# A change to a kernel

A Trainium2 kernel in raw Bass. Each change is traced through the code before it is run; then its result is given, and at the end why.

## The inputs

From the reference program:

~~~python
D_MODEL = 1024
BATCH = 1
SEQ = 1024
DEPTH = 1
DEC_BATCH = 8
DEC_SEQ = 4
PAST_LEN = 1024
PAGE_SIZE = 128
D_MIX = D_MODEL
MLA_HEADS = 8
QK_NOPE_DIM = 64
QK_ROPE_DIM = 32
QK_HEAD_DIM = QK_NOPE_DIM + QK_ROPE_DIM
V_HEAD_DIM = 64
Q_LORA_RANK = 256
KV_LORA_RANK = 128
MLA_WIDTH = MLA_HEADS * V_HEAD_DIM
RET_HEADS = 8
RET_DK = 64
RET_DV = 64
RET_WIDTH = RET_HEADS * RET_DV
RET_CHUNK = 128
ROPE_THETA = 10000.0
QUERY_BLOCK = 128
IN_SIZES = (Q_LORA_RANK, KV_LORA_RANK, QK_ROPE_DIM, RET_HEADS * RET_DK, RET_HEADS * RET_DK, RET_HEADS * RET_DV, RET_WIDTH)
D_IN = sum(IN_SIZES)
PEER_KEYS = 128
PEER_EXPERTS = PEER_KEYS * PEER_KEYS
PEER_HEADS = 8
PEER_QDIM = 256
PEER_TOPK = 16
PEER_BLOCK = 256
EPS = 1e-6
kernel_name = "hymba_mla_retnet_peer_step"
_drawn_inputs = setup_inputs
def setup_inputs(seed: int = 0) -> dict:
    key = jax.random.key(seed)
    ks = jax.random.split(key, 24)
    n_pages = PAST_LEN // PAGE_SIZE
    n_used = DEC_BATCH * n_pages
    n_pool = n_used + n_used // 4
    def nrm(k, shape, scale):
        return jax.random.normal(k, shape, jnp.float32) * scale
    def gain(k, shape):
        return 1.0 + 0.02 * jax.random.normal(k, shape, jnp.float32)
    page_table = jax.random.permutation(ks[0], n_pool)[:n_used].reshape(DEC_BATCH, n_pages).astype(jnp.int32)
    return {
        'x_prompt': nrm(ks[1], (BATCH, SEQ, D_MODEL), 1.0),
        'x_sample': nrm(ks[2], (DEC_BATCH, DEC_SEQ, D_MODEL), 1.0),
        'cache_kv_latent': nrm(ks[3], (DEPTH, n_pool, PAGE_SIZE, KV_LORA_RANK), 1.0),
        'cache_k_rope': nrm(ks[4], (DEPTH, n_pool, PAGE_SIZE, QK_ROPE_DIM), 1.0),
        'state_ret': nrm(ks[5], (DEPTH, DEC_BATCH, RET_HEADS, RET_DK, RET_DV), 0.5),
        'page_table': page_table,
        'attn_norm_w': gain(ks[6], (DEPTH, D_MODEL)),
        'w_in': nrm(ks[7], (DEPTH, D_MODEL, D_IN), D_MODEL ** -0.5),
        'q_a_norm_w': gain(ks[8], (DEPTH, Q_LORA_RANK)),
        'w_uq': nrm(ks[9], (DEPTH, Q_LORA_RANK, MLA_HEADS * QK_HEAD_DIM), Q_LORA_RANK ** -0.5),
        'q_norm_w': gain(ks[10], (DEPTH, QK_HEAD_DIM)),
        'kv_a_norm_w': gain(ks[11], (DEPTH, KV_LORA_RANK)),
        'w_ukv': nrm(ks[12], (DEPTH, KV_LORA_RANK, MLA_HEADS * (QK_NOPE_DIM + V_HEAD_DIM)), KV_LORA_RANK ** -0.5),
        'k_norm_w': gain(ks[13], (DEPTH, QK_HEAD_DIM)),
        'ret_norm_w': gain(ks[14], (DEPTH, RET_WIDTH)),
        'w_o': nrm(ks[15], (DEPTH, D_MIX, D_MODEL), D_MIX ** -0.5),
        'ffn_norm_w': gain(ks[16], (DEPTH, D_MODEL)),
        'w_peer_q': nrm(ks[17], (DEPTH, D_MODEL, PEER_HEADS * PEER_QDIM), D_MODEL ** -0.5),
        'peer_sub_keys1': nrm(ks[18], (DEPTH, PEER_KEYS, PEER_QDIM // 2), (PEER_QDIM // 2) ** -0.5),
        'peer_sub_keys2': nrm(ks[19], (DEPTH, PEER_KEYS, PEER_QDIM // 2), (PEER_QDIM // 2) ** -0.5),
        'peer_u': nrm(ks[20], (DEPTH, PEER_EXPERTS, D_MODEL), D_MODEL ** -0.5),
        'peer_v': nrm(ks[21], (DEPTH, PEER_EXPERTS, D_MODEL), 0.3),
    }
def setup_inputs(seed=0):
    import zlib
    import numpy as np
    out = dict(_drawn_inputs(seed))
    spreads = {}
    factors = {'q_a_norm_w': 8.0,
     'q_norm_w': 7.205,
     'k_norm_w': 8.0,
     'ret_norm_w': 3.692,
     'ffn_norm_w': 2.708}
    for name, (base, spread) in spreads.items():
        noise = np.random.default_rng([zlib.crc32(name.encode()), seed]).standard_normal(out[name].shape)
        drawn = base * np.exp(spread * noise) if base else spread * noise
        out[name] = __import__('jax').numpy.asarray(drawn.astype(out[name].dtype))
    for name, factor in factors.items():
        out[name] = (out[name] * factor).astype(out[name].dtype)
    return out
~~~

## The kernel

This version passes the check below. Parts that the changes do not touch are left out, as marked.

~~~python
from contextlib import ExitStack
import concourse.bass as bass
from concourse import mybir
ALU = mybir.AluOpType
ACT = mybir.ActivationFunctionType
F32 = mybir.dt.float32
I32 = mybir.dt.int32
U32 = mybir.dt.uint32
AX_X = mybir.AxisListType.X
P = 128
D = 1024
DC = D // P
TILES = 8
ST = 32
SEQS, STEPS = 8, 4
PAGES = 8
H = 8
NOPE, ROPE = 64, 32
QK = NOPE + ROPE
QR, KVR = 256, 128
# ... lines 21 to 28 stand in the diff
PQ_0 = O_0 + N_O
# ... lines 30 to 35 left out
SCALE = QK ** -0.5
LOWEST = -3.0e38
class Steps:
    def __init__(self, eng, sem):
        self.eng, self.sem, self.n, self.last = eng, sem, 0, None
    def done(self, instruction):
        instruction.then_inc(self.sem, 1)
        self.n += 1
        self.last = (self.sem, self.n)
    def raises(self, instruction, sem, value):
        instruction.then_inc(sem, 1)
        self.last = (sem, value)
    def wait(self, behind=0):
        if self.last is None:
            return
        sem, value = self.last
        if behind:
            assert sem is self.sem
# ... lines 54 to 62 left out
        self.n, self.last = 0, None
# ... lines 64 to 71 left out
PIECE_AT = {tw: i for i, tw in enumerate(piece_order())}
def piece_homes():
    homes, uses, last, turn = {}, {}, {}, 0
# ... lines 75 to 117 left out
def over(ap, axis, shape):
# ... lines 119 to 128 stand in the diff
        mix_rows = nc.dram_tensor("mix_rows", (ST, D), F32).ap()
        pair_rows = nc.dram_tensor("pair_rows", (P, D), F32).ap()
        def sb(name, shape, dt=F32):
            return ctx.enter_context(nc.sbuf_tensor(name, shape, dt))
        def sem(name):
            return ctx.enter_context(nc.semaphore(name))
        ps = ctx.enter_context(nc.psum_tensor("ps", [P, 8, 512], F32))
        acc = ps[:, 0:2, :]
        def bank(i, n=P, w=512):
            return ps[0:n, 2 + i, 0:w]
        ident = sb("ident", [P, P])
# ... lines 140 to 162 left out
        kT = sb("kT", [P, H, D])
# ... lines 164 to 173 left out
        ms8 = sb("ms8", [P, 16])
# ... lines 175 to 180 left out
        top_c = sb("top_c", [P, K], U32)
        ab = sb("ab", [P, 2, K], U32)
# ... lines 183 to 190 stand in the diff
        junk_lat = arena[:, 3840:4096]
# ... lines 192 to 210 left out
        cand = arena[:, 1280:1536]
# ... lines 212 to 236 stand in the diff
            return piece_of(t, N_IN)[:, 0:2 * 768].rearrange("p (c n) -> p c n", c=2)
# ... lines 238 to 255 left out
        BATCH = 4
# ... lines 257 to 260 left out
        QT = spare_v[:, 0:256].rearrange("p (b h s) -> p b h s", b=SEQS, h=H)
        QPC = spare_v[:, 256:512]
# ... lines 263 to 302 left out
        QPT = h_cur[:, :].rearrange("p (q b h s) -> p q b h s", q=4, b=SEQS, h=H)
# ... lines 304 to 308 left out
        ss_k = arena[:, 3456:3744].rearrange("p (b c) -> p b c", b=BATCH)
# ... lines 310 to 316 stand in the diff
        const_in = sem("const_in")
# ... lines 318 to 324 stand in the diff
        squares = sem("squares")
# ... lines 326 to 366 left out
        gate_in = sem("gate_in")
# ... lines 368 to 379 stand in the diff
        sample_spread_ps = sem("sample_spread_ps")
        xn_spread = sem("xn_spread")
        y_ready = sem("y_ready")
        y_stored = sem("y_stored")
# ... lines 384 to 401 left out
# ... lines 402 to 408 stand in the diff
# ... lines 409 to 438 left out
# ... lines 439 to 445 stand in the diff
# ... lines 446 to 451 left out
# ... lines 452 to 458 stand in the diff
            bounds = []
            for t in range(TILES + 1):
                at = (t - 1) * SLOTS + sum(sum(two) for two in PEER[TURN_OVER:])
# ... lines 462 to 464 left out
                else:
                    sizes, before, after = LAST, [], []
# ... lines 467 to 473 stand in the diff
                self.stretch, self.bounds, self.step, self.at = stretch, sites(), 0, 0
            def __call__(self):
                upto = self.bounds[self.step]
                self.step += 1
                if upto > self.at:
                    self.stretch(self.at, upto)
# ... lines 480 to 487 stand in the diff
# ... lines 488 to 500 left out
            def load_piece(t, w):
# ... lines 502 to 505 left out
                if held:
                    sp.wait_ge(piece_done, PIECE_AT[held] + 1)
# ... lines 508 to 516 left out
            def front(t):
# ... lines 518 to 547 left out
                if t not in B_TILES:
                    sp.wait_ge(scores_ready, H * (t + 1))
                    sp.dma_start(table[:], ffn_w.partition_broadcast(P)).then_inc(ffn_in, 16)
# ... lines 551 to 564 left out
            def load_guest(g):
                sp.wait_ge(dot_done, (g - 2) * SLOTS)
# ... lines 567 to 570 left out
            def load_pair(t):
                sp.wait_ge(piece_done, PIECE_AT[t - 1, PIECES - 1] + 1)
                sp.wait_ge(pair_out, 32 * (GUESTS.index(t) + 1))
                sp.dma_start(pair_r, pair_rows).then_inc(pair_in, 16)
# ... lines 575 to 586 stand in the diff
# ... lines 587 to 591 left out
                for j in range(PAGES):
                    sp.dma_start(page(b, j), cache_latent[bass.ds(page_no(b, j), 1)].rearrange("o p c -> (o p) c")).then_inc(latents_in[b % BATCH], 16)
            def load_raw(b):
                if b >= BATCH:
                    sp.wait_ge(raw_taken, BATCH)
                for j in range(PAGES):
                    sp.dma_start(raw_rows[b % BATCH][:, j * ROPE:(j + 1) * ROPE],
                                 cache_rope[bass.ds(page_no(b, j), 1)].rearrange("o p c -> (o p) c")).then_inc(raw_in[b // 2], 16)
# ... lines 600 to 604 left out
            def load_sample(i):
                if i == 0:
                    for dst, src in ((x_s, x_sample), (rope_s[0:ST], rope_rows[TILES * P:TILES * P + ST, :]), (wkT, w_ukT),
# ... lines 608 to 610 left out
                        sp.dma_start(dst, src).then_inc(s_const_in, 16)
# ... lines 612 to 629 left out
            for dst, src in ((ident, eye), (attn_wc, attn_w)):
                sp.dma_start(dst[:], src).then_inc(first_in, 16)
            for w in range(2):
                load_piece(0, w)
            for dst, src in ((kva_wb, kva_w.partition_broadcast(P)), (qa_wc, qa_w),
# ... lines 635 to 641 stand in the diff
            for w in range(O_0, PIECES):
                load_piece(TILES, w)
                if w == O_0 + 3:
                    store_y(TILES - 2)
# ... lines 646 to 652 stand in the diff
            sp.wait_ge(s_mix_out, 16 * 2)
            sp.wait_ge(pair_out, 32 * len(HOSTS))
# ... lines 655 to 726 stand in the diff
# ... lines 727 to 740 left out
            def sample_piece(w):
# ... lines 742 to 749 left out
                mm.then_inc(piece_done, 1)
# ... lines 751 to 1125 left out
            def spread_sample():
                pe.wait_ge(sample_f, 1)
                pe.matmul(ps[:, 4, 0:P], spread[:], mix[0:ST, 0:P], start=True, stop=True)
                pe.matmul(ps[:, 4, P:2 * P], spread[:], gates[0:ST, 0], start=True, stop=True)
# ... lines 1130 to 1181 stand in the diff
                if scale is None:
                    src = bank(1).rearrange("p (c q) -> p c q", c=4)[:, :, 0:n]
                    own.raises(act.activation(xT[:, 4:8, 0:n], src, ACT.Copy), xT_b, turn_no(t, j))
                else:
                    for c in range(4):
                        ins = act.activation(xT[:, 4 + c, 0:n], bank(1, P, c * P + n)[:, c * P:], ACT.Copy, scale=scale[:, 4 + c:5 + c])
# ... lines 1188 to 1194 left out
            def norm_in(t, n):
                if t == TILES:
                    act.wait_ge(s_const_in, 16 * 9)
                else:
                    act.wait_ge(tile_in, 48 * (t + 1))
                    if t >= 3:
                        act.wait_ge(y_stored, 16 * (t - 2))
# ... lines 1202 to 1298 left out
            def attention(t, s):
# ... lines 1300 to 1304 left out
                if 1 <= s <= H:
# ... lines 1306 to 1311 left out
                    if t < 4:
                        ins = act.activation(probT[:, h % 2, 0:(t + 1) * P], bank(2, P, (t + 1) * P), ACT.Copy)
                    else:
                        ins = act.activation(probT[:, h % 2, 512:(t + 1) * P], bank(3, P, (t - 3) * P), ACT.Copy)
# ... lines 1316 to 1323 left out
            def peer(t, s, n):
                if s < H:
                    act.wait_ge(piece_done, PIECE_AT[t, PQ_0 + s] + 1)
# ... lines 1327 to 1329 left out
                    dst = pq[:, s % 2, :].rearrange("p (j q) -> p j q", j=2)[:, :, 0:n]
                    own.raises(act.activation(dst, src, ACT.Copy), pq_ready, H * t + s + 1)
            def copy_keys(t, s, n):
                if s >= 1:
                    h = s - 1
                    act.wait_ge(keys_ps, H * t + h + 1)
                    if h >= 2:
# ... lines 1337 to 1345 stand in the diff
                slots()
# ... lines 1347 to 1352 left out
                for s in range(H + 1):
                    if s == 4 and following:
                        norm_in(t + 1, following)
# ... lines 1356 to 1364 stand in the diff
                lat_squares(t, n)
                slots()
# ... lines 1367 to 1373 stand in the diff
                turned_copy(t, 0, n, attn_wc)
# ... lines 1375 to 1377 left out
                for w in range(1, N_IN, 2):
# ... lines 1379 to 1385 stand in the diff
                        take_sample_pieces(w // 2)
# ... lines 1387 to 1391 left out
            def prompt_front(t, slots):
# ... lines 1393 to 1407 left out
# ... lines 1408 to 1415 stand in the diff
                    act.wait_ge(sT_ps, b - 1)
                own.wait()
                to = cT[b // BATCH][b % 2]
# ... lines 1419 to 1481 left out
# ... lines 1482 to 1488 stand in the diff
                own.raises(act.activation(xn[:, 0, 512:1024], bank(1), ACT.Copy), xn_spread, 1)
# ... lines 1490 to 1502 stand in the diff
            own = Steps(dve, vec)
            def do(instruction_of, *args, behind=0, **kwargs):
                own.wait(behind)
                own.done(instruction_of(*args, **kwargs))
            def do_signal(sem_, value, instruction_of, *args, behind=0, **kwargs):
                own.wait(behind)
                own.raises(instruction_of(*args, **kwargs), sem_, value)
            def root(n, w, at=(root_x, root_y, root_t)):
                x, y, z = (a[0:n, 0:w] for a in at)
                do(dve.tensor_scalar, y.bitcast(I32), x.bitcast(I32), 1, None, ALU.logical_shift_right)
                do(dve.tensor_scalar, y.bitcast(I32), y.bitcast(I32), -1.0, float(0x5f3759df), ALU.mult, ALU.add)
                for _ in range(3):
# ... lines 1515 to 1555 stand in the diff
                if scale is None:
                    do_signal(xT_a, turn_no(t, j), dve.tensor_copy, dst, src)
                else:
                    do_signal(xT_a, turn_no(t, j), dve.tensor_tensor, dst, src, over(scale[:, 0:4], 2, [P, 4, n]), ALU.mult)
            def norm_in(t, n):
                dve.wait_ge(squares, square_no(t, 1))
                at = of_s(t, 1, 0)
# ... lines 1563 to 1573 left out
            def rotate(dst, src, cos, sin, tmp, shape, signal=None):
                half = shape[-1] // 2
# ... lines 1576 to 1736 left out
            def peer(t, h, n, slots):
# ... lines 1738 to 1749 left out
                for j in range(2):
                    do(dve.tensor_reduce, e12[0:n, j], hot[0:n, j], AX_X, ALU.add, behind=1)
# ... lines 1752 to 1776 stand in the diff
# ... lines 1777 to 1780 left out
# ... lines 1781 to 1787 stand in the diff
                        if t + 1 == S_TILE:
                            norm_in(TILES, ST)
                    if 1 <= s <= here:
# ... lines 1791 to 1797 stand in the diff
# ... lines 1798 to 1808 left out
                if t == S_TILE:
                    dve.wait_ge(s_turned, 1)
                    do_signal(s_xT, 1, dve.tensor_tensor, xT_s, ps[:, 5, 0:DC * ST].rearrange("p (c t) -> p c t", c=DC),
# ... lines 1812 to 1818 stand in the diff
                slots()
# ... lines 1820 to 1830 stand in the diff
# ... lines 1831 to 1841 left out
            def prompt_front(t, slots):
# ... lines 1843 to 1860 left out
# ... lines 1861 to 1868 stand in the diff
# ... lines 1869 to 1887 left out
                for a in range(2):
                    src = bank(2 + a, P, 128).rearrange("p (r b s) -> p b r s", r=4, b=SEQS)
                    dst = QT.rearrange("p b (r a) s -> p a b r s", a=2)[:, a]
# ... lines 1891 to 1991 left out
            def sample_batch(i, slots):
# ... lines 1993 to 2016 left out
                if i == 1:
                    dve.wait_ge(piece_done, PIECE_AT[t, N_IN + 1] + 1)
                    do_signal(s_mla_taken, 1, dve.tensor_copy, mla_s, bank(0, ST))
                slots()
            def sample_mixer(slots):
# ... lines 2022 to 2034 left out
# ... lines 2035 to 2043 stand in the diff
            do_signal(R_ready, 1, dve.memset, R[:], 0.0)
            dve.wait_ge(first_in, 32)
# ... lines 2046 to 2049 left out
            sample_rest(slots)
# ... lines 2051 to 2057 stand in the diff
    def rope(pos, width):
        half = width // 2
# ... lines 2060 to 2085 left out
    out = dict(
        rope_rows=rope_rows, rope_pages=rope_pages, mask_rows=mask_rows, mask_new=mask_new,
        decay_in=inner(P).transpose(1, 0, 2), decay_cross=np.exp(lg[None] * (i[:, None] + 1)),
        decay_k=np.exp(lg[None] * (P - 1 - i[:, None])) * f(0.125), decay_state=pairs(np.exp(lg * P)),
# ... lines 2090 to 2097 stand in the diff
def kernel(x_prompt, x_sample, cache_kv_latent, cache_k_rope, state_ret, page_table, attn_norm_w, w_in,
# ... lines 2099 to 2117 left out
    ins = dict(
# ... lines 2119 to 2123 left out
        q_w=np.asarray(q_norm_w)[0], kva_w=np.asarray(kv_a_norm_w)[0],
# ... lines 2125 to 2131 stand in the diff
                R_prompt=(H, 64, 64), lat_sample=(ST, KVR), pe_sample=(ST, ROPE), R_sample=(SEQS, H, 64, 64))
# ... lines 2133 to 2145 left out
~~~

## The check

Each version is built for the chip and then run in the instruction-level simulator with its race detector on. The run must end, and the outputs must be finite and agree with the reference within bounds. A version can fail by a data race, a semaphore race, a deadlock, NaN or inf, wrong values, a read of memory that it has not written, or a refusal by the build. The simulator fills memory that was never written with NaN and refuses most reads of bytes that still belong to an earlier tile. The race detector takes semaphore waits and drains, with what follows from them, as order. Queue order serves between TensorE's matmuls and transposes, except in the row-tile case below; on another engine it does not order a compute instruction's write after an earlier compute instruction's read, whatever the distance. It also counts as data races, when nothing orders them, two engines on one PSUM bank and 32-partition quadrant, reads included; two matmuls from different row tiles of one tiling mode into one bank and quadrant; and two Pool instructions in which different Q7 cores both read or both write the same 16 partitions, the cores being counted from each operand's start partition. A wait on an engine's compute instruction covers its earlier compute instructions. Most reads of SBUF or PSUM bytes last written under another tensor's name are refused, padding included.

## Change 1, to the kernel above

~~~diff
--- before.py
+++ after.py
@@ -21,8 +21,9 @@
 LAT = QR + KVR + ROPE
 K = 16
 SLOTS = H * K
-GROUPS, GS = 4, 32
-U_RING, V_RING = 8, 9
+GS = 32
+RING, DIAGS = 9, 5
+GELU_LAG, SUM_LAG = 2, 3
 PIECE = 256
 N_IN, N_LAT, N_O, N_PQ = 10, 2, 4, 8
 O_0 = N_IN + N_LAT
@@ -119,10 +120,10 @@
     return ap.unsqueeze(axis).to_broadcast(shape)
 def hybrid_decoder_step(nc, x_prompt, x_sample, cache_latent, cache_rope, state, page_table,
                         attn_w, weights, qa_w, q_w, kva_w, w_ukT, k_w, ret_w,
-                        ffn_w, keys1T, keys2T, up_rows, down_rows,
+                        ffn_w, keys1T, keys2T, expert_rows,
                         rope_rows, rope_pages, mask_rows, mask_new, decay_in, decay_cross, decay_k,
                         decay_state, s_decay_in, s_decay_cross, s_decay_k, s_decay_state, s_same,
-                        eye, place_rows, place_new, spread_new,
+                        eye, stack_new, spread_new,
                         y_prompt, y_sample, lat_prompt, pe_prompt, R_prompt, lat_sample, pe_sample,
                         R_sample):
     with ExitStack() as ctx:
@@ -183,8 +184,7 @@
         e12 = sb("e12", [P, 2, K])
         top_v = sb("top_v", [P, H, K])
         gate_x = sb("gate_x", [P, H, K])
-        place_p = sb("place_p", [P, P])
-        place_s = sb("place_s", [ST, P])
+        stack = sb("stack", [P, ST])
         spread = sb("spread", [ST, P])
         arena = sb("arena", [P, 4096])
         junk = arena[:, 3072:4096]
@@ -212,25 +212,20 @@
         cand2 = arena[:, 1536:1792]
         hot = arena[:, 1792:2304].rearrange("p (a k j) -> p a k j", a=2, k=K)
         ybuf = arena[:, 2304:3328]
-        u_ring = sb("u_ring", [P, U_RING, D])
-        v_ring = sb("v_ring", [P, V_RING, D])
-        codesT = sb("codesT", [P, 2, SLOTS], U32)
-        coefT = sb("coefT", [P, 2, GS])
-        Z = sb("Z", [P, GS * GS])
+        ring = sb("ring", [P, RING, 2 * D])
+        diag = sb("diag", [P, DIAGS, P])
         h_cur = sb("h_cur", [P, D])
         codes = sb("codes", [P, 2, SLOTS], U32)
         gates = sb("gates", [P, 2, SLOTS])
         dots = sb("dots", [P, SLOTS])
-        gelus = sb("gelus", [P, SLOTS])
-        coefs = sb("coefs", [P, SLOTS])
+        gate_n = sb("gate_n", [P, H])
+        gate_s = sb("gate_s", [P, H])
         dec_in = table[:, :].rearrange("p (h i) -> p h i", h=H)
         def piece_of(t, w):
             b = PIECE_HOME[t, w][0]
             if b < 2:
                 return wbuf[:, b].rearrange("p c n -> p (c n)")
-            ring = (u_ring, v_ring)[(b - 2) // 4]
-            at = 2 * ((b - 2) % 4)
-            return ring[:, at:at + 2, :].rearrange("p a d -> p (a d)")
+            return ring[:, b - 2]
         def weights_of(t, w):
             return piece_of(t, w).rearrange("p (c n) -> p c n", c=DC)
         def uq_of(t):
@@ -310,7 +305,6 @@
         kpw8 = arena[:, 3744:4000]
         root_s = (table[:, 0:288], table[:, 288:576], table[:, 576:864])
         mla_s = qflat[0:ST, 0:512]
-        Zs = kT[:, 0]
         def page(b, j):
             return spare_k[:, 2 * (b % BATCH) + j // 4, (j % 4) * KVR:(j % 4 + 1) * KVR]
         first_in = sem("first_in")
@@ -318,7 +312,6 @@
         const_set = sem("const_set")
         tile_in = sem("tile_in")
         w_in_buf = [sem(f"w_in_{i}") for i in range(10)]
-        first_codes = sem("first_codes")
         piece_done = sem("piece_done")
         vec = sem("vector_steps")
         act_s = sem("scalar_steps")
@@ -368,12 +361,11 @@
         gate_exp = sem("gate_exp")
         handed = sem("handed")
         h_moved = sem("h_moved")
-        u_in = [sem(f"u_in_{i}") for i in range(U_RING)]
-        v_in = [sem(f"v_in_{i}") for i in range(V_RING)]
+        gates_ready = sem("gates_ready")
+        row_in = [sem(f"row_in_{i}") for i in range(RING)]
         dot_done = sem("dot_done")
         gelu_done = sem("gelu_done")
-        coefT_done = sem("coefT_done")
-        Z_ready = sem("Z_ready")
+        diag_ready = sem("diag_ready")
         acc_set = sem("acc_set")
         v_done = sem("v_done")
         sample_f = sem("sample_f")
@@ -402,7 +394,6 @@
         s_pages_in = sem("s_pages_in")
         raw_taken = sem("raw_taken")
         qpt_set = sem("qpt_set")
-        Zs_set = sem("Zs_set")
         s_state_in = sem("s_state_in")
         s_cnew_in = sem("s_cnew_in")
         s_q_ready = sem("s_q_ready")
@@ -439,7 +430,7 @@
         s_o = sem("s_o")
         s_oT_ps = sem("s_oT_ps")
         s_oT = sem("s_oT")
-        N_CONST = 14
+        N_CONST = 13
         PROJECT = [3, 3, 4, 4, 3, 3]
         QKV = [3, 2, 3, 3, 2, 2]
         ATTEND = [4] * H + [5, 5]
@@ -452,7 +443,8 @@
         FRONTS[1] = [3, 3, 4, 4, 4, 5] + [2] * 6 + [1] * H + [2, 2] + [4, 3, 4, 3, 4, 4, 4, 4, 3, 4] + [2, 2, 2, 2, 1, 2]
         FRONTS[2] = [3, 3, 4, 4, 4, 4] + [2] * 6 + [1, 2, 1, 1, 2, 1, 1, 1, 1, 1] + [1] + [3, 2, 2] * BATCH + [2, 2, 2, 2] + [2, 2, 2, 2, 1, 2]
         FRONTS[3] = [3, 3, 4, 4, 2, 2] + [2] * 6 + [1, 2, 1, 2, 1, 2, 1, 1, 2, 1] + [1] + [3, 3, 2] * BATCH + [2, 2, 2, 1] + [2, 2, 2, 2, 1, 2]
-        LAST = [9, 9, 5, 3, 3, 3] + [3, 3] * H + [2, 2] + [58]
+        LAST = [5, 5, 5, 4, 4, 4] + [3, 4] * H + [3, 3] + [21 + SUM_LAG]
+        HEADS_HERE = 6
         PEER = [[2, 2], [2, 2], [2, 1], [2, 2], [2, 2], [1, 2], [2, 2], [1, 2], [2, 2]]
         TURN_OVER = 4
         def sites():
@@ -467,7 +459,7 @@
                 for n in sizes + before + after:
                     at += n
                     bounds.append(max(at, 0))
-            assert at == SLOTS * TILES + GS, at
+            assert at == SLOTS * TILES + SUM_LAG, at
             return bounds
         class Pace:
             def __init__(self, stretch):
@@ -480,8 +472,8 @@
                     self.at = upto
         def slots_of(t):
             return GS if t == TILES else SLOTS
-        def group_no(t, g):
-            return GROUPS * t + g
+        def heads_here(t):
+            return HEADS_HERE if t + 1 < TILES else H
         block = ctx.enter_context(nc.Block())
         @block.sync
         def _(sp):
@@ -575,12 +567,9 @@
             def store_y(t):
                 sp.wait_ge(y_ready, t + 1)
                 if t < TILES:
-                    y = y_prompt[t * P:(t + 1) * P, :].rearrange("(a q) d -> q a d", a=4)
-                    sp.dma_start(y, ybuf[:]).then_inc(y_stored, 16)
+                    sp.dma_start(y_prompt[t * P:(t + 1) * P, :], ybuf[:]).then_inc(y_stored, 16)
                 else:
-                    y = y_sample.rearrange("(m c) d -> c m d", c=4)
-                    for c in range(4):
-                        sp.dma_start(y[c], ybuf[32 * c:32 * c + 8]).then_inc(y_stored, 16)
+                    sp.dma_start(y_sample, ybuf[0:ST]).then_inc(y_stored, 16)
             def page_no(b, j):
                 return sp.value_load(ptab[0:1, b * PAGES + j:b * PAGES + j + 1], min_val=0, max_val=cache_latent.shape[0] - 1)
             def load_latents(b):
@@ -635,7 +624,7 @@
                              (q_wb, q_w.partition_broadcast(P)), (k_wb, k_w.partition_broadcast(P)),
                              (ret_wb, ret_w.partition_broadcast(P)), (dec_cross, decay_cross), (dec_k, decay_k),
                              (dec_state, decay_state), (k1T, keys1T), (k2T, keys2T), (ptab, page_table),
-                             (place_p, place_rows), (place_s, place_new), (spread, spread_new)):
+                             (stack, stack_new), (spread, spread_new)):
                 sp.dma_start(dst[:], src).then_inc(const_in, 16)
             for t in range(TILES):
                 front(t)
@@ -646,7 +635,7 @@
             sp.dma_start(R_prompt.rearrange("(r h) k v -> (h k) r v", h=2), R[:]).then_inc(R_stored, 16)
             store_y(TILES - 1)
             store_y(TILES)
-            sp.wait_ge(y_stored, 16 * (TILES + 4))
+            sp.wait_ge(y_stored, 16 * (TILES + 1))
             sp.wait_ge(lat_stored, 32 * (TILES + 1))
             sp.wait_ge(s_R_stored, 16 * 32)
             sp.wait_ge(R_stored, 16)
@@ -655,72 +644,64 @@
         @block.gpsimd
         def _(pool):
             pool.iota(iota16[:], [[1, K]], channel_multiplier=0, allow_small_or_imprecise_dtypes=True).then_inc(const_set, 1)
-            pool.memset(Z[:], 0.0).then_inc(const_set, 1)
-            def u_rows(t, k):
-                i = t * SLOTS + k
-                if i == 0:
-                    pool.wait_ge(first_codes, 1)
-                    pool.wait_ge(piece_done, PIECE_AT[0, O_0 + 3] + 1)
-                elif i == K:
-                    pool.wait_ge(handed, 1)
-                elif k % GS == 0:
-                    pool.wait_ge(handed, group_no(t, k // GS) + 1)
-                if i >= U_RING:
-                    pool.wait_ge(dot_done, i - U_RING + 1)
+            def gather(i):
+                t, k = divmod(i, SLOTS)
+                if i < 8:
+                    pool.wait_ge(piece_done, PIECE_AT[0, O_0 + i] + 1)
+                if t == TILES and k == 0:
+                    pool.wait_ge(handed, H * TILES + 1)
+                elif t < TILES and k % K == 0:
+                    pool.wait_ge(handed, H * t + k // K + 1)
+                if i >= RING:
+                    pool.wait_ge(v_done, i - RING + 1)
                 pool.indirect_dma_start(
-                    out=u_ring[:, i % U_RING, :], out_offset=None, in_=up_rows,
+                    out=ring[:, i % RING, :], out_offset=None, in_=expert_rows,
                     in_offset=bass.IndirectOffsetOnAxis(ap=codes[:, t % 2, k:k + 1], axis=0),
-                ).then_inc(u_in[i % U_RING], 16)
-            def v_rows(t, g, j):
-                v = t * SLOTS + g * GS + j
-                if v == 0:
-                    pool.wait_ge(piece_done, PIECE_AT[0, O_0 + 7] + 1)
-                if v >= V_RING:
-                    pool.wait_ge(v_done, v - V_RING + 1)
-                at = g * GS + (j if t == TILES else (j % 4) * 8 + j // 4)
-                pool.indirect_dma_start(
-                    out=v_ring[:, v % V_RING, :], out_offset=None, in_=down_rows,
-                    in_offset=bass.IndirectOffsetOnAxis(ap=codesT[:, t % 2, at:at + 1], axis=0),
-                ).then_inc(v_in[v % V_RING], 16)
-            for k in range(GS):
-                u_rows(0, k)
-            for t in range(TILES):
-                for g in range(GROUPS):
-                    for j in range(GS):
-                        v_rows(t, g, j)
-                        if g + 1 < GROUPS:
-                            u_rows(t, (g + 1) * GS + j)
-                        else:
-                            u_rows(t + 1, j)
-            for j in range(GS):
-                v_rows(TILES, 0, j)
+                ).then_inc(row_in[i % RING], 16)
+            def make_diag(i):
+                t, k = divmod(i, SLOTS)
+                if t == TILES and k == 0:
+                    pool.wait_ge(gates_ready, H * TILES + H + 1)
+                elif t < TILES and k % K == 0:
+                    pool.wait_ge(gates_ready, H * t + k // K + 1)
+                pool.wait_ge(gelu_done, i + 1)
+                if i >= DIAGS:
+                    pool.wait_ge(v_done, i - DIAGS + 1)
+                of, m = (stack, ST) if t == TILES else (ident, P)
+                pool.tensor_scalar(diag[:, i % DIAGS, 0:m], of[:], dots[:, k:k + 1], gates[:, t % 2, k:k + 1],
+                                   ALU.mult, ALU.mult).then_inc(diag_ready, 1)
+            rows = TILES * SLOTS + GS
+            for i in range(RING):
+                gather(i)
+            pool.wait_ge(first_in, 32)
+            pool.wait_ge(const_in, 16 * N_CONST)
+            for i in range(DIAGS - 1):
+                make_diag(i)
+            for i in range(RING, rows):
+                make_diag(i - RING + DIAGS - 1)
+                gather(i)
+            for i in range(rows - RING + DIAGS - 1, rows):
+                make_diag(i)
         @block.tensor
         def _(pe):
             def set_acc(t):
-                n, place = (ST, place_s) if t == TILES else (P, place_p)
+                n = ST if t == TILES else P
                 pe.wait_ge(h_moved, t + 1)
                 if t:
                     pe.wait_ge(y_ready, t)
                 for c in range(2):
-                    mm = pe.matmul(acc[:, c, :], place[0:n, :], h_cur[0:n, c * 512:(c + 1) * 512], start=True, stop=False)
+                    mm = pe.matmul(acc[0:n, c, :], ident[0:n, 0:n], h_cur[0:n, c * 512:(c + 1) * 512], start=True, stop=False)
                 mm.then_inc(acc_set, 1)
-            def v_round(t, g, r):
-                if g == 0 and r == 0:
+            def add_row(i):
+                t, k = divmod(i, SLOTS)
+                n = ST if t == TILES else P
+                if k == 0:
                     set_acc(t)
-                if r == 0:
-                    pe.wait_ge(Z_ready, group_no(t, g) + 1)
-                last = r >= 14 and g == (0 if t == TILES else GROUPS - 1)
-                for half in range(2):
-                    for j in range(2 * r, 2 * r + 2):
-                        c = j % 4
-                        v = t * SLOTS + g * GS + j
-                        at = (j if t == TILES else 8 * c + j // 4) * GS
-                        if half == 0:
-                            pe.wait_ge(v_in[v % V_RING], 16 * (v // V_RING + 1))
-                        mm = pe.matmul(acc[32 * c:32 * c + 32, half, :], (Zs if t == TILES else Z)[:, at:at + GS],
-                                       v_ring[:, v % V_RING, half * 512:(half + 1) * 512], start=False, stop=last)
-                        if half == 1:
-                            mm.then_inc(v_done, 1)
+                pe.wait_ge(diag_ready, i + 1)
+                for c in range(2):
+                    mm = pe.matmul(acc[0:n, c, :], diag[:, i % DIAGS, 0:n], ring[:, i % RING, D + c * 512:D + (c + 1) * 512],
+                                   start=False, stop=(k == slots_of(t) - 1))
+                mm.then_inc(v_done, 1)
             def turn(t, j, src, n):
                 if t == TILES and j == 1:
                     pe.wait_ge(s_mix_in, 16)
@@ -1130,52 +1111,40 @@
                 for c in range(2):
                     mm = pe.matmul(bank(c), spread[:], xn[0:ST, 0, c * 512:(c + 1) * 512], start=True, stop=True)
                 mm.then_inc(sample_spread_ps, 1)
-            def rounds(done, upto):
-                for n in range(max(done - GS, 0) // 2, max(upto - GS, 0) // 2):
-                    v_round(n // 64, n // 16 % GROUPS, n % 16)
+            def rows_added(done, upto):
+                for i in range(max(done - SUM_LAG, 0), max(upto - SUM_LAG, 0)):
+                    add_row(i)
             pe.wait_ge(first_in, 32)
-            slots = Pace(rounds)
+            slots = Pace(rows_added)
             for t in range(TILES):
                 prompt_front(t, slots)
             sample_rest(slots)
-            for r in range(16):
-                v_round(TILES, 0, r)
+            for k in range(GS):
+                add_row(TILES * SLOTS + k)
         @block.scalar
         def _(act):
             own = Steps(act, act_s)
-            def gelu(t, g):
-                act.wait_ge(dot_done, t * SLOTS + (g + 1) * GS)
-                at = slice(g * GS, (g + 1) * GS)
-                act.activation(gelus[:, at], dots[:, at], ACT.Gelu).then_inc(gelu_done, 1)
-            def make_Z(t, g):
-                act.wait_ge(coefT_done, group_no(t, g) + 1)
-                if t == TILES:
-                    act.wait_ge(Zs_set, 1)
-                elif group_no(t, g) >= 1:
-                    act.wait_ge(v_done, group_no(t, g) * GS)
-                for i in range(4):
-                    if t < TILES:
-                        of = slice(32 * i, 32 * i + 32)
-                        out = Z[of, :].rearrange("p (c x) -> p c x", c=4)[:, :, i:i + 253:36]
-                        src = coefT[of, g % 2].rearrange("p (c r) -> p c r", c=4)
-                    else:
-                        out, src = Zs[:, 32 * i:32 * i + 904:129], coefT[:, 0, i:GS:4]
-                    ins = act.activation(out, src, ACT.Copy)
-                ins.then_inc(Z_ready, 1)
+            def gelu(first, end):
+                t = first // SLOTS
+                at = slice(first - t * SLOTS, end - t * SLOTS)
+                act.wait_ge(dot_done, end)
+                act.activation(dots[:, at], dots[:, at], ACT.Gelu).then_inc(gelu_done, end - first)
             def put_y(t):
-                act.wait_ge(v_done, min((t + 1) * SLOTS, TILES * SLOTS + GS))
+                n = ST if t == TILES else P
+                act.wait_ge(v_done, t * SLOTS + slots_of(t))
                 if t:
                     act.wait_ge(y_stored, 16 * t)
                 own.wait()
-                own.raises(act.activation(ybuf, acc.rearrange("p a b -> p (a b)"), ACT.Copy), y_ready, t + 1)
-            def groups(done, upto):
-                for at in range(done + 1, upto + 1):
-                    if at % GS == 2 and at > GS:
-                        make_Z(*divmod(at // GS - 1, GROUPS))
-                    if at % GS == 0 and at <= SLOTS * TILES:
-                        gelu(*divmod(at // GS - 1, GROUPS))
-                    if at % SLOTS == GS and at > SLOTS:
-                        put_y(at // SLOTS - 1)
+                own.raises(act.activation(ybuf[0:n], acc[0:n].rearrange("p a b -> p (a b)"), ACT.Copy), y_ready, t + 1)
+            def gelus_and_sums(done, upto):
+                at, end = max(done - GELU_LAG, 0), min(max(upto - GELU_LAG, 0), SLOTS * TILES)
+                while at < end:
+                    to = min(end, at + 4, (at // SLOTS + 1) * SLOTS)
+                    gelu(at, to)
+                    at = to
+                t = (upto - SUM_LAG) // SLOTS - 1
+                if t >= 0 and done - SUM_LAG < (t + 1) * SLOTS:
+                    put_y(t)
             def turned_copy(t, j, n, scale):
                 act.wait_ge(turned, turn_no(t, j))
                 own.wait()
@@ -1337,9 +1306,10 @@
                         act.wait_ge(keys_used, H * t + h - 1)
                     own.raises(act.activation(sS[0:n, h % 2], ps[0:n, 6 + h % 2, 0:256].rearrange("p (j k) -> p j k", j=2), ACT.Copy),
                                keys_copied, H * t + h + 1)
-            def gate_exps(t, n):
-                act.wait_ge(gate_in, t + 1)
-                own.raises(act.activation(gate_x[0:n], gate_x[0:n], ACT.Exp), gate_exp, t + 1)
+            def gate_exps(t, h, n):
+                act.wait_ge(gate_in, H * t + h + 1)
+                own.raises(act.activation(gate_x[0:n, h], top_v[0:n, h], ACT.Exp, bias=gate_n[0:n, h:h + 1],
+                                          accum_out=gate_s[0:n, h:h + 1]), gate_exp, H * t + h + 1)
             def out_and_peer(t, n, slots, following):
                 turned_copy(t, 1, n, None)
                 slots()
@@ -1356,9 +1326,13 @@
                         if t + 1 == S_TILE:
                             norm_in(TILES, ST)
                     copy_keys(t, s, n)
+                    if 2 <= s < heads_here(t) + 2:
+                        gate_exps(t, s - 2, n)
                     slots()
                     peer(t, s, n)
                     slots()
+                if t + 1 >= TILES:
+                    gate_exps(t, H - 1, n)
                 if t + 1 in HOSTS:
                     norm_guest(t + 2)
             def projected(t, n, slots):
@@ -1367,7 +1341,8 @@
                 guest_values_and_gates(t)
                 slots()
                 slots()
-                gate_exps(t - 1, P)
+                for h in range(HEADS_HERE, H):
+                    gate_exps(t - 1, h, P)
                 for _ in range(3):
                     slots()
             def project(t, n, slots):
@@ -1379,7 +1354,8 @@
                     if w == 1:
                         lat_squares(t, n)
                     if w == 5 and t:
-                        gate_exps(t - 1, P)
+                        for h in range(HEADS_HERE, H):
+                            gate_exps(t - 1, h, P)
                     if w >= 5:
                         slots()
                     if t == S_TILE:
@@ -1408,8 +1384,6 @@
                 if t in B_TILES:
                     sample_batch(B_TILES.index(t), slots)
                 out_and_peer(t, P, slots, P if t + 1 < TILES and t + 1 not in GUESTS else 0)
-                if t == TILES - 1:
-                    gate_exps(t, P)
             def pages_turned(b):
                 act.wait_ge(pageT_ps, b + 1)
                 if b >= 2:
@@ -1482,7 +1456,6 @@
             def sample_rest(slots):
                 t, n = TILES, ST
                 out_and_peer(t, n, slots, 0)
-                gate_exps(t, n)
                 act.wait_ge(sample_spread_ps, 1)
                 own.wait()
                 own.done(act.activation(xn[:, 0, 0:512], bank(0), ACT.Copy))
@@ -1490,13 +1463,13 @@
                 slots()
             norm_in(0, P)
             act.wait_ge(first_in, 32)
-            slots = Pace(groups)
+            slots = Pace(gelus_and_sums)
             for t in range(TILES):
                 prompt_front(t, slots)
                 own.close()
             sample_rest(slots)
-            gelu(TILES, 0)
-            make_Z(TILES, 0)
+            for k in range(0, GS, 4):
+                gelu(TILES * SLOTS + k, TILES * SLOTS + k + 4)
             put_y(TILES)
         @block.vector
         def _(dve):
@@ -1515,41 +1488,33 @@
                     do(dve.tensor_tensor, z, y, y, ALU.mult)
                     do(dve.scalar_tensor_tensor, out=z, in0=z, scalar=-0.5, in1=x, op0=ALU.mult, op1=ALU.mult)
                     do(dve.scalar_tensor_tensor, out=y, in0=z, scalar=1.5, in1=y, op0=ALU.add, op1=ALU.mult)
-            def make_coefs(t, g):
-                at = slice(g * GS, (g + 1) * GS)
-                dve.wait_ge(gelu_done, group_no(t, g) + 1)
-                if group_no(t, g) >= 2:
-                    dve.wait_ge(Z_ready, group_no(t, g) - 1)
-                do(dve.tensor_tensor, coefs[:, at], gelus[:, at], gates[:, t % 2, at], ALU.mult)
-                do_signal(coefT_done, group_no(t, g) + 1, dve.transpose, coefT[:, g % 2], coefs[:, at])
             def dot(t, k):
                 i = t * SLOTS + k
-                dve.wait_ge(u_in[i % U_RING], 16 * (i // U_RING + 1))
-                u = u_ring[:, i % U_RING, :]
+                dve.wait_ge(row_in[i % RING], 16 * (i // RING + 1))
+                u = ring[:, i % RING, 0:D]
                 dve.tensor_tensor_reduce(u, u, xn[:, t % 2], 1.0, 0.0, ALU.mult, ALU.add,
                                          dots[:, k:k + 1]).then_inc(dot_done, 1)
             def expert_slots(done, upto):
-                for i in range(done, upto):
-                    if i % GS == 1 and i > GS:
-                        make_coefs(*divmod(i // GS - 1, GROUPS))
-                    if i >= SLOTS * TILES:
-                        continue
+                for i in range(done, min(upto, SLOTS * TILES)):
                     dot(*divmod(i, SLOTS))
-            def hand_numbers(t, g):
-                if t >= 2 and g == 0:
-                    dve.wait_ge(v_done, SLOTS * (t - 1))
-                at = slice(g * GS, (g + 1) * GS)
-                do_signal(handed, group_no(t, g) + 1, dve.transpose, codesT[:, t % 2, at], codes[:, t % 2, at])
             def hand_sample():
                 t = TILES
                 do_signal(sample_f, 1, dve.tensor_copy, mix[0:ST, 0:P], codes[0:ST, 0])
                 dve.wait_ge(sample_spread_ps, 1)
                 for j in range(4):
                     of = slice(32 * j, 32 * j + 32)
-                    do(dve.tensor_copy, codes[of, t % 2, 0:GS], ps[of, 4, 32 * j:32 * j + 32])
-                    do(dve.tensor_copy, gates[of, t % 2, 0:GS], ps[of, 4, P + 32 * j:P + 32 * j + 32])
-                dve.wait_ge(v_done, SLOTS * (t - 1))
-                do_signal(handed, group_no(t, 0) + 1, dve.transpose, codesT[:, t % 2, 0:GS], codes[:, t % 2, 0:GS])
+                    dst, src = codes[of, t % 2, 0:GS], ps[of, 4, 32 * j:32 * j + 32]
+                    if j < 3:
+                        do(dve.tensor_copy, dst, src)
+                    else:
+                        do_signal(handed, H * TILES + 1, dve.tensor_copy, dst, src)
+                for j in range(4):
+                    of = slice(32 * j, 32 * j + 32)
+                    dst, src = gates[of, t % 2, 0:GS], ps[of, 4, P + 32 * j:P + 32 * j + 32]
+                    if j < 3:
+                        do(dve.tensor_copy, dst, src)
+                    else:
+                        do_signal(gates_ready, H * TILES + H + 1, dve.tensor_copy, dst, src)
             def turned_copy(t, j, n, scale):
                 dve.wait_ge(turned, turn_no(t, j))
                 src, dst = bank(0).rearrange("p (c q) -> p c q", c=4)[:, :, 0:n], xT[:, 0:4, 0:n]
@@ -1752,25 +1717,18 @@
                 own.wait()
                 ins = dve.scalar_tensor_tensor(out=codes[0:n, t % 2, h * K:(h + 1) * K], in0=e12[0:n, 0], scalar=128.0,
                                                in1=e12[0:n, 1], op0=ALU.mult, op1=ALU.add)
-                if t == 0 and h == 0:
-                    own.raises(ins, first_codes, 1)
+                if t < TILES:
+                    own.raises(ins, handed, H * t + h + 1)
                 else:
                     own.done(ins)
-                if t < TILES and h % 2 == 1:
-                    hand_numbers(t, h // 2)
-            def gate_logits(t, n):
-                ask_gates(t, n)
-                take_gates(t, n)
-            def ask_gates(t, n):
-                do_signal(gate_in, t + 1, dve.tensor_tensor, gate_x[0:n], top_v[0:n],
-                          top_v[0:n, :, 0:1].to_broadcast([n, H, K]), ALU.subtract)
-            def take_gates(t, n):
-                dve.wait_ge(gate_exp, t + 1)
-                do(dve.tensor_reduce, ms8[0:n, 0:8], gate_x[0:n], AX_X, ALU.add)
-                do(dve.reciprocal, ms8[0:n, 0:8], ms8[0:n, 0:8])
-                do(dve.tensor_tensor, gates[0:n, t % 2].rearrange("p (h k) -> p h k", h=H), gate_x[0:n],
-                   over(ms8[0:n, 0:8], 2, [n, H, K]), ALU.mult)
-            HEADS_HERE = 6
+                do_signal(gate_in, H * t + h + 1, dve.tensor_scalar, gate_n[0:n, h:h + 1], top_v[0:n, h, 0:1], -1.0, None, ALU.mult)
+            def take_gates(t, h, n):
+                dve.wait_ge(gate_exp, H * t + h + 1)
+                if t >= 2 and h == 0:
+                    dve.wait_ge(v_done, SLOTS * (t - 1))
+                do(dve.reciprocal, gate_s[0:n, h:h + 1], gate_s[0:n, h:h + 1])
+                do_signal(gates_ready, H * t + h + 1, dve.tensor_scalar, gates[0:n, t % 2, h * K:(h + 1) * K], gate_x[0:n, h],
+                          gate_s[0:n, h:h + 1], None, ALU.mult)
             def out_and_peer(t, n, slots, following):
                 turned_copy(t, 1, n, None)
                 slots()
@@ -1781,7 +1739,7 @@
                 slots()
                 turned_copy(t, 2, n, None)
                 slots()
-                here = HEADS_HERE if t + 1 < TILES else H
+                here = heads_here(t)
                 for s in range(H + 1):
                     if s == HEADS_HERE and following:
                         norm_in(t + 1, following)
@@ -1791,7 +1749,11 @@
                         peer(t, s - 1, n, slots)
                     else:
                         slots()
+                    if 2 <= s < here + 2:
+                        take_gates(t, s - 2, n)
                     slots()
+                if here == H:
+                    take_gates(t, H - 1, n)
                 if t + 1 in HOSTS:
                     norm_guest(t + 2)
             def project(t, n, slots):
@@ -1812,7 +1774,7 @@
                               over(attn_wc[:], 2, [P, DC, ST]), ALU.mult)
                 if t == 0:
                     dve.wait_ge(const_in, 16 * N_CONST)
-                    dve.wait_ge(const_set, 2)
+                    dve.wait_ge(const_set, 1)
                     do(dve.tensor_scalar, ret_wb[:], ret_wb[:], 0.5, None, ALU.mult)
                 slots()
                 latents(t, n)
@@ -1820,11 +1782,10 @@
                 head_before(6)
                 slots()
                 head_before(7)
+                slots()
                 if t:
-                    ask_gates(t - 1, P)
-                slots()
-                if t:
-                    take_gates(t - 1, P)
+                    for h in range(HEADS_HERE, H):
+                        take_gates(t - 1, h, P)
                 latents_turned(t, n)
                 slots()
                 rotate_retention(t, n, 4, 3, rq)
@@ -1861,8 +1822,6 @@
                 if t in B_TILES:
                     sample_batch(B_TILES.index(t), slots)
                 out_and_peer(t, P, slots, P if t + 1 < TILES and t + 1 not in GUESTS else 0)
-                if t == TILES - 1:
-                    gate_logits(t, P)
             def sample_queries(slots):
                 t, n = TILES, ST
                 do(dve.tensor_tensor, heads(kd[0:n]), heads(rk[0:n]), over(dec_k_s[0:n], 2, [n, H, 64]), ALU.mult)
@@ -2035,9 +1994,7 @@
                 slots()
             def sample_rest(slots):
                 t, n = TILES, ST
-                do_signal(Zs_set, 1, dve.memset, Zs, 0.0)
                 out_and_peer(t, n, slots, 0)
-                gate_logits(t, n)
                 hand_sample()
                 slots()
             norm_in(0, P)
@@ -2051,7 +2008,6 @@
             dve.wait_ge(xn_spread, 1)
             for k in range(GS):
                 dot(TILES, k)
-            make_coefs(TILES, 0)
 def shape_constants():
     import numpy as np
     f = np.float32
@@ -2090,8 +2046,7 @@
         s_decay_in=s_in.reshape(ST, H * ST), s_decay_cross=np.exp(lg[None, :, None] * (s[:, None, None] + 1)) * same[:, None, :],
         s_decay_k=np.exp(lg[None] * (STEPS - 1 - s[:, None])) * f(0.125), s_decay_state=pairs(np.exp(lg * STEPS)),
         s_same=same, eye=np.eye(P),
-        place_rows=np.eye(P)[:, [32 * (i % 4) + i // 4 for i in range(P)]],
-        place_new=np.array([[float(i // 32 == n % 4 and i % 32 == n // 4) for i in range(P)] for n in range(ST)]),
+        stack_new=np.tile(np.eye(ST), (4, 1)),
         spread_new=np.tile(np.eye(ST), (1, 4)),
     )
     return {k: np.ascontiguousarray(v, dtype=f) for k, v in out.items()}
@@ -2125,7 +2080,7 @@
         w_ukT=w_uk.T.reshape(4, P, KVR).transpose(1, 0, 2), k_w=np.asarray(k_norm_w)[0],
         ret_w=np.asarray(ret_norm_w)[0], ffn_w=np.asarray(ffn_norm_w)[0],
         keys1T=np.asarray(peer_sub_keys1)[0].T, keys2T=np.asarray(peer_sub_keys2)[0].T,
-        up_rows=np.asarray(peer_u)[0], down_rows=np.asarray(peer_v)[0],
+        expert_rows=np.concatenate([np.asarray(peer_u)[0], np.asarray(peer_v)[0]], 1),
     )
     ins.update(shape_constants())
     outs = dict(y_prompt=(TILES * P, D), y_sample=(ST, D), lat_prompt=(TILES * P, KVR), pe_prompt=(TILES * P, ROPE),
~~~

### Trace

1. The hunks in order.
 - Constants: `RING, DIAGS = 9, 5` and `GELU_LAG, SUM_LAG = 2, 3` replace groups of 32.
 - Arguments: `expert_rows`, `stack_new`.
 - SBUF: `ring` [P,9,2048], `diag` [P,5,P], `stack`, `gate_n` and `gate_s` come; `u_ring`, `v_ring`, `codesT`, `coefT`, `Z`, `Zs`, `gelus`, `coefs` and the place matrices go.
 - Semaphores: `gates_ready`, `row_in`, `diag_ready` come; `first_codes`, `u_in`, `v_in`, `coefT_done`, `Z_ready`, `Zs_set` go.
 - SP: y stores are plain and `y_stored` ends at 16*9.
 - Pool: one gather per slot, plus `make_diag`.
 - PE: `add_row` into `acc` (banks 0 and 1), with rows in natural order.
 - ACT: in-place Gelu in chunks up to 4, `put_y` at lag 3, Exp per head.
 - DVE: per-head `handed`, `gate_in`, `gates_ready`; constants at the host.

2. Space. New: 73,728 + 2,560 + 128 + 64 = 76,480 bytes per partition. Old: 69,632 + 1,024 + 256 + 4,096 + 1,024 + 1,024 + 256 = 77,312. The total shrinks.

3. Arithmetic of a prompt slot. `diag` is `ident * dots * gates`, with K=128 and M=128. The matmul gives coef[p] * row[p] in row p, on top of `ident` times `h_cur`. `start=True` occurs only in `set_acc`, once per bank, and later matmuls cover the same partitions and columns, so no bits are cleared midway. `y_prompt` in natural order matches, since the permutation matrix is gone.

4. Arithmetic of the sample. `np.tile(np.eye(ST), (4, 1))` gives stack[32j+n, n] = 1, so output row n sums the four partitions 32j+n. `hand_sample` puts slots 32j..32j+31 in partitions 32j.., which matches. `stack` is [P,32] and `diag[:, x, 0:32]` is its destination. Shapes agree, and Pool touches SBUF only, always from partition 0.

5. Is a ring slot overwritten early? `gather(i)` waits `v_done >= i-8`, so row i-9, the previous user, is finished. That matmul waited `diag_ready`, whose `make_diag` waited `gelu_done`, whose Gelu waited `dot_done`; so the in-place product in `ring[:, x, 0:D]` is also finished. Trips: i=9 waits 1, i=500 waits 492, i=1055 waits 1047. PE reads columns D onward, apart from the DVE write.

6. First use of the ring against weight pieces: `if i < 8` waits for piece O_0+i. Homes 2..9 now lie in ring slots 0..7. Before, slots 0..3 of the homes freed at O_0+3 and 4..7 at O_0+7, which fits one piece per home in order. The code of `piece_homes` is left out. Ten homes taken cyclically put piece 12 in home 2 and 19 in home 9.

7. `diag` reuse: i=5 waits `v_done >= 1`, i=1055 waits 1051, always row i-5. PE waits `diag_ready >= i+1`. The final Pool loop begins at 1056-9+4 = 1051, and the middle loop ended at 1050. All 1056 are made once.

8. `dots` is single. Could `dot(t+1,k)` overwrite a coefficient still needed? Its row came from a gather behind v_done i-8, far past i-128, so the Pool read is over. `gelu_done` rises by `end - first`, from one engine in order, so i+1 is met only after the covering Gelu.

9. Gates. `gate_in` is raised to H*t+h+1 by DVE, ACT writes `gate_x` and `gate_s`, and DVE waits `gate_exp`. The next tile's Exp waits a `gate_in` that follows `take_gates` on DVE. `gates[t%2]` waits `v_done >= 128*(t-1)`, all rows of tile t-2. Counts: 64 before the sample, 72 after its heads, 73 from `hand_sample`; Pool waits H*8+8+1 = 73. `handed` is not raised for t=8 until 65, and Pool waits 65. Tiles 0..6 do heads 0..5 in the loop at s=2..7 and heads 6, 7 later; tiles 7 and 8 do 0..6 and then 7. ACT and DVE agree.

10. Codes buffer: peer(t) rewrites `codes[:, t%2]` after all dots of t-2 waited their `row_in`, so those gathers are complete. In `hand_sample`, `sample_spread_ps` orders the PE read of `gates[0:ST,0]` before the overwrite.

11. Does the tight lag deadlock? At a site moving from u to upto, DVE needs gather up to upto-1, hence Gelu upto-6. ACT reached u-2 at the previous site, which allows dots up to u+2; a site of 4 or 5 needs ACT at the same site. With size 5, the first chunk is gelu(u-2, u+2), which waits for count u+2; dots reach u+3 unaided, so it opens. PE had reached u-3 rows, enough for gather u+5.

12. So ACT must reach a 4-row site without waiting on something DVE does after it. In `projected`, `gate_exps` for heads 6 and 7 stand after three sites and before the fourth. DVE prints `slots()`, `latents`, `slots()`, `head_before(6)`, `slots()`, `head_before(7)`, `slots()`. If no site is hidden before these, head 7 comes after site 3 and the two match. A hidden earlier site, or one inside `head_before`, would put head 7 behind site 4 of size 4 and lock. Lines 1798 to 1808 and `head_before` are left out, so this stays open.

13. Sites count: the last tile starts at 896+18 = 914; LAST adds 27 + 56 + 6 + 24 = 113, giving 1027 = 1024 + 3, so the assert holds. `put_y(7)` falls in that last site, where PE adds up to 1024.

14. `put_y(t-1)` now comes at tile t, s=4, second site (upto 132), not in the next project. `ybuf` (2304:3328) overlaps `junk` (3072:4096). `norm_in(t+1)` at s=4 runs before it and waits `y_stored >= 16*(t-1)`, the stores up to tile t-2, which is exact. `norm_guest(t+2)` now runs after `put_y(t-1)`; its waits and buffer are left out, so nothing is claimed. `cand`, `cand2` and `hot` end at 2304, clear of `ybuf`.

15. `own.wait(behind)` asserts its own semaphore. `take_gates` now ends in a raise; `peer` already followed a raise (`hand_numbers`). The start of `latents_turned` is left out. `const_in` counts 13 transfers and `const_set` one, as now waited.

16. Weighing: every printed chain closes. The riskiest new access is the gather into `ring`, closed by `pool.wait_ge(v_done, i - RING + 1)`. Remaining doubts are a deadlock at the project sites and a race on `ybuf` through `norm_guest`, both on unseen lines. The forecast is that it should pass.

Verdict before the run: it passes the check (chance of passing: 62 in 100).

### Result

The version passed the check. It also gave the right result on a Trainium2 chip.

## Why change 1 passed

A near version deadlocked:

~~~text
DeadlockException: Deadlock detected!
simulate(): machine quiescent with 52 timeline(s) still parked — deadlock:
  core 0 I-18243: parked on SemWait { wait: SyncWait { sync_type: semaphore, id: 175, ant_name: Some("diag_ready"), wait_mode: sem_ge_imm, wait_value: Some(1002), wait_reg: None }, receive_overhead_ns: 29 }
  core 0 I-20957: parked on SemWait { wait: SyncWait { sync_type: semaphore, id: 173, ant_name: Some("dot_done"), wait_mode: sem_ge_imm, wait_value: Some(1024), wait_reg: None }, receive_overhead_ns: 4 }
[cut]
~~~

From that version to this one:

~~~diff
--- before.py
+++ after.py
@@ -1140,5 +1140,5 @@
                 at, end = max(done - GELU_LAG, 0), min(max(upto - GELU_LAG, 0), SLOTS * TILES)
                 while at < end:
-                    to = min(end, (at // SLOTS + 1) * SLOTS)
+                    to = min(end, at + 4, (at // SLOTS + 1) * SLOTS)
                     gelu(at, to)
                     at = to
~~~

The pass depends on how far the dots can run ahead of Gelu. Pool issues `make_diag(i - RING + DIAGS - 1)` before `gather(i)`, so gather i follows diagonal i-5, which waits for `gelu_done` i-4. With `gelu_done` at g, 4 or more, the last gather is g+4 and `dot_done` stops at g+5. A Gelu chunk may therefore cover at most five rows; `to = min(end, at + 4, ...)` keeps it to four.

The place where the cap is needed is the largest site, the last one, `[21 + SUM_LAG]` = 24 rows, from 1003 to 1027. ACT enters it with 1001 Gelus done. Chunk 1001..1004 waits for `dot_done` 1005, and the dots reach 1006. The next waits for 1009, and they reach 1010.

Without the `at + 4` term, this site is one Gelu over 1001..1023. Its wait is `dot_done` 1024, the value in the message. The dots stop at 1006, because gather 1006 stands behind `make_diag(1001)`, which needs `gelu_done` 1002. PE's row 1001 waits for `diag_ready` 1002, also in the message. The message prints both waits; that these are the ACT and PE instructions is likely from the values. The rule comes from the code: in-order Pool issue plus the waits.

The trace in hindsight. Step 11 decided it: it found the lookahead limit and the four-row chunk that opens. It tried only a site of 5 rows. Step 13 added up the site of 24 but never tested its chunks, though that is where the near version hangs.

Step 11, "enough for gather u+5", is true of the PE count only: `v_done` allows it, but gather u+5 also follows `make_diag(u)`, which needs `gelu_done` u+1. With u-2 Gelus done, the last gather is u+2.

Step 2, "+ 1,024 + 1,024 + 256", counts a last 256 that no removed buffer has. The old total is 77,056, so the space still shrinks, by 576 bytes.

Steps 6, 12 and 14 leaned on left-out lines. The pass settles their doubts for the checker: piece homes, project sites, and `ybuf` beside `norm_guest`.

To carry over. When a ring couples several engines through paced sites, compute how far the producer can run ahead given the issue order on the queue that does both jobs, and test every batched wait against it, the largest site first.
